# A change to a kernel

A Trainium2 kernel in Tile for eight cores. Each change is traced through the code before it is run; then its result is given, and at the end why.

## The inputs

From the reference program:

~~~python
D_MODEL = 1024
BATCH = 1
SEQ = 1024
DEPTH = 1
POOL_WINDOWS = (2, 4, 8, 16)
POOL_GROUPS = len(POOL_WINDOWS)
POOL_GROUP_DIM = D_MODEL // 8
POOL_WIDTH = POOL_GROUPS * POOL_GROUP_DIM
DN_HEAD_DIM = 128
DN_HEADS = D_MODEL // 128
DN_WIDTH = DN_HEADS * DN_HEAD_DIM
CONV_WIDTH = 4
CHUNK = 64
FFN_HIDDEN = ((8 * D_MODEL // 3) + 127) // 128 * 128
N_SUBLAYERS = 3
RMS_EPS = 1e-6
L2_EPS = 1e-6
MIX_IN_SIZES = (POOL_WIDTH, DN_WIDTH, DN_WIDTH, DN_WIDTH, DN_WIDTH, DN_HEADS, DN_HEADS, D_MODEL, D_MODEL)
MIX_IN_WIDTH = int(sum(MIX_IN_SIZES))
MIX_IN_SPLITS = tuple(int(s) for s in np.cumsum(MIX_IN_SIZES)[:-1])
kernel_name = "hybrid_pool_deltanet_macaron_adaln"
_drawn_inputs = setup_float32
def setup_float32(seed: int = 0) -> dict:
    key = jax.random.key(0)
    ks = jax.random.split(key, 20)
    D, L, F = D_MODEL, DEPTH, FFN_HIDDEN
    def nrm(k, shape, fan_in):
        return jax.random.normal(k, shape, jnp.float32) * fan_in ** -0.5
    x = jax.random.normal(ks[0], (BATCH, SEQ, D), jnp.float32)
    c = jax.random.normal(ks[1], (BATCH, D), jnp.float32)
    ada_w = 0.5 * nrm(ks[2], (L, D, N_SUBLAYERS * 3 * D), D)
    ada_b = 0.01 * jax.random.normal(ks[3], (L, N_SUBLAYERS * 3 * D), jnp.float32)
    norm_g = 1.0 + 0.05 * jax.random.normal(ks[4], (L, N_SUBLAYERS, D), jnp.float32)
    ffn1_w_in = nrm(ks[5], (L, D, 2 * F), D)
    ffn1_w_out = nrm(ks[6], (L, F, D), F)
    ffn2_w_in = nrm(ks[7], (L, D, 2 * F), D)
    ffn2_w_out = nrm(ks[8], (L, F, D), F)
    mix_w_in = nrm(ks[9], (L, D, MIX_IN_WIDTH), D)
    conv_w = nrm(ks[10], (L, CONV_WIDTH, 3 * DN_WIDTH), CONV_WIDTH)
    a_log = jnp.log(jax.random.uniform(ks[11], (L, DN_HEADS), jnp.float32, minval=1.0, maxval=16.0))
    dt = jnp.exp(jax.random.uniform(ks[12], (L, DN_HEADS), jnp.float32,
                                    minval=math.log(1e-3), maxval=math.log(1e-1)))
    dt_bias = dt + jnp.log(-jnp.expm1(-dt))
    dn_norm_g = 1.0 + 0.05 * jax.random.normal(ks[13], (L, DN_HEAD_DIM), jnp.float32)
    pool_w = nrm(ks[14], (L, POOL_GROUPS, POOL_GROUP_DIM, POOL_GROUP_DIM), POOL_GROUP_DIM)
    pool_scale = 1.0 + 0.1 * jax.random.normal(ks[15], (L, POOL_WIDTH), jnp.float32)
    pool_proj = nrm(ks[16], (L, POOL_WIDTH, D), POOL_WIDTH)
    dn_proj = nrm(ks[17], (L, DN_WIDTH, D), DN_WIDTH)
    mix_w_out = nrm(ks[18], (L, D, D), D)
    final_g = 1.0 + 0.05 * jax.random.normal(ks[19], (D,), jnp.float32)
    return {"x": x, "c": c, "ada_w": ada_w, "ada_b": ada_b, "norm_g": norm_g,
            "ffn1_w_in": ffn1_w_in, "ffn1_w_out": ffn1_w_out,
            "ffn2_w_in": ffn2_w_in, "ffn2_w_out": ffn2_w_out,
            "mix_w_in": mix_w_in, "conv_w": conv_w, "a_log": a_log, "dt_bias": dt_bias,
            "dn_norm_g": dn_norm_g, "pool_w": pool_w, "pool_scale": pool_scale,
            "pool_proj": pool_proj, "dn_proj": dn_proj, "mix_w_out": mix_w_out,
            "final_g": final_g}
def setup_float32(seed=0):
    import zlib
    import numpy as np
    out = dict(_drawn_inputs(seed))
    spreads = {}
    factors = {'ada_b': 6.341, 'norm_g': 3.496, 'dn_norm_g': 8.0, 'pool_scale': 3.628}
    for name, (base, spread) in spreads.items():
        noise = np.random.default_rng([zlib.crc32(name.encode()), seed]).standard_normal(out[name].shape)
        drawn = base * np.exp(spread * noise) if base else spread * noise
        out[name] = __import__('jax').numpy.asarray(drawn.astype(out[name].dtype))
    for name, factor in factors.items():
        out[name] = (out[name] * factor).astype(out[name].dtype)
    return out
def setup_inputs():
    return {k: jnp.asarray(v).astype(jnp.bfloat16) for k, v in setup_float32(0).items()}
~~~

## The kernel

This version passes the check below. Parts that the changes do not touch are left out, as marked.

~~~python
import numpy as np
import ml_dtypes
from concourse import mybir
import concourse.bass as bass
AF = mybir.ActivationFunctionType
ALU = mybir.AluOpType
BF = mybir.dt.bfloat16
F32 = mybir.dt.float32
AX = mybir.AxisListType
G8 = [list(range(8))]
ALLC = ("core_a", "core_b", "hbm")
T = 1024
D = 1024
TB = 256
NB = T // TB
NT = TB // 128
HS = 352
MT = [(0, 128), (128, 128), (256, 96)]
# ... lines 19 to 31 left out
def _const_bf():
    p = np.arange(128)
    ident = np.eye(128, dtype=np.float32)
    cols = [ident]
    j = p[:, None]
    i = p[None, :]
    for l in range(7):
        m = ((j >> (l + 1)) == (i >> (l + 1))) & (((j >> l) & 1) == 0) & (((i >> l) & 1) == 1)
        cols.append(m.astype(np.float32))
    return np.concatenate(cols, axis=1).astype(ml_dtypes.bfloat16)
def _const_f32():
    p = np.arange(128)
    ident = np.eye(128, dtype=np.float32)
    upper = (p[:, None] <= p[None, :]).astype(np.float32)
    neg = np.where(p[:, None] <= p[None, :], 0.0, -1e30).astype(np.float32)
    return np.concatenate([ident, upper, neg], axis=1)
def _core_table():
    rows = []
    for r in range(8):
# ... lines 51 to 54 left out
        rows.append(onehot + cont + [1.0 / w] + corr + [0.0] * 4)
    return np.array(rows, dtype=np.float32)
def kernel(tc, ins, outs):
    nc = tc.nc
    out = outs[0]
    mm = nc.tensor.matmul
    from contextlib import ExitStack
    with ExitStack() as es:
        P1 = es.enter_context(tc.tile_pool(name="const", bufs=1))
        PB = es.enter_context(tc.tile_pool(name="blk", bufs=1))
# ... lines 65 to 72 stand in the diff
            return PS.tile([128, 512], F32, name="sml")
        def smlb():
            return PS.tile([128, 1024], BF, name="smlb", tag="sml")
        cbf_d = nc.inline_tensor(_const_bf(), name="cbf_d")
        cf_d = nc.inline_tensor(_const_f32(), name="cf_d")
        ct_d = nc.inline_tensor(_core_table(), name="ct_d")
# ... lines 79 to 146 stand in the diff
        onesf = P1.tile([128, 128], F32, name="onesf")
        onesb = P1.tile([128, 128], BF, name="onesb")
        nc.gpsimd.memset(onesf[:], 1.0)
        nc.gpsimd.memset(onesb[:], 1.0)
        nhalf = P1.tile([128, 8], F32, name="nhalf")
        nc.gpsimd.memset(nhalf[:], -0.5)
        def rsq(dst, src):
            nc.gpsimd.tensor_tensor(dst, src, nhalf[:, 0:src.shape[-1]], ALU.pow)
        strm = [None]
        def exchange(dst, src, kind, pat, st=None):
            with tc.collective(replica_groups=G8, shared_outs=[dst], sems=1, stream=strm[0]) as cc:
# ... lines 158 to 179 stand in the diff
        nc.vector.tensor_copy(rowsT[:], prw[:, 0:96])
        mod = P1.tile([128, 72], F32, name="mod")
        gA = P1.tile([128, 3, 8], F32, name="gA")
        def ada_fin(ar, lo, hi):
            nc.vector.tensor_reduce(mod[:, lo:hi], ar[:].rearrange("p r c -> p c r"), AX.X, ALU.add)
# ... lines 185 to 191 stand in the diff
            return mod[:, s * 24 + k:s * 24 + k + 1]
        ss0 = P1.tile([128, 8], F32, name="ss0")
        rs0 = P1.tile([128, 8], F32, name="rs0")
        h1 = P1.tile([128, 8, T], BF, name="h1")
        xoT = P1.tile([128, T], BF, name="xoT")
        for t in range(8):
            junk = P0.tile([128, 1024], BF, name="junk")
            if t % 2 == 0:
                nc.scalar.activation(junk[:], xn[:, t, :], AF.Square, accum_out=ss0[:, t:t + 1])
            else:
                nc.vector.tensor_tensor_reduce(junk[:], xn[:, t, :], xn[:, t, :], 1.0, 0.0, ALU.mult, ALU.add, ss0[:, t:t + 1])
        for t4 in range(NB):
            tsl = slice(t4 * NT, (t4 + 1) * NT)
            nc.gpsimd.tensor_scalar(rs0[:, tsl], ss0[:, tsl], 1.0 / D, EPS, ALU.mult, ALU.add)
            rsq(rs0[:, tsl], rs0[:, tsl])
            for t in range(t4 * NT, (t4 + 1) * NT):
                nc.vector.tensor_scalar(xn[:, t, :], xn[:, t, :], rs0[:, t:t + 1], None, ALU.mult)
            for k in range(8):
                pt = smlb()
                for tt in range(NT):
                    t = t4 * NT + tt
                    nc.tensor.transpose(pt[:, tt * 128:(tt + 1) * 128], xn[:, t, k * 128:(k + 1) * 128], ident)
                dst = h1[:, k, t4 * TB:(t4 + 1) * TB]
                if k % 2 == 0:
                    nc.vector.tensor_scalar(dst, pt[:, 0:TB], gA[:, 0, k:k + 1], sh(0, k), ALU.mult, ALU.add)
                else:
                    nc.scalar.activation(dst, pt[:, 0:TB], AF.Identity, bias=sh(0, k), scale=gA[:, 0, k:k + 1])
        pxo = smlb()
# ... lines 220 to 238 stand in the diff
        nc.vector.tensor_copy(r2T[:, 0:17], pr2[:, 0:17])
        cdiag = P1.tile([128, 12, 128], BF, name="cdiag")
        for j in range(12):
            nc.vector.tensor_scalar(cdiag[:, j, :], ident, r2T[:, j:j + 1], None, ALU.mult)
        dng = r2T[:, 12:13]
        for g in range(4):
            nc.vector.tensor_scalar(ppj[:, g, :], ppj[:, g, :], r2T[:, 13 + g:14 + g], None, ALU.mult)
        pwT = P0.tile([128, 4, 128], BF, name="pwT")
        ppw = smlb()
        for g in range(4):
            nc.tensor.transpose(ppw[:, g * 128:(g + 1) * 128], plw[:, g, :], ident)
        nc.vector.tensor_copy(pwT[:].rearrange("p g n -> p (g n)"), ppw[:, 0:512])
        wcomb = P1.tile([64, 8, 128], BF, name="wcomb")
        for g2 in range(2):
            pwc = sml()
            for q in range(4):
                r = g2 * 4 + q
                mm(pwc[0:64, q * 128:(q + 1) * 128], lhsT=pwT[:, r // 2, (r % 2) * 64:(r % 2) * 64 + 64], rhs=ppj[:, r // 2, :], start=True, stop=True)
            nc.vector.tensor_copy(wcomb[:, g2 * 4:g2 * 4 + 4, :].rearrange("p g n -> p (g n)"), pwc[0:64, :])
        nalog = P1.tile([128, 1], F32, name="nalog")
        dtb = P1.tile([128, 1], F32, name="dtb")
# ... lines 260 to 272 stand in the diff
            evc[0] += 1
            if evc[0] % 2:
# ... lines 275 to 300 stand in the diff
        MW = TB + 2 * NT
        def send_x(msg):
            sqo = PW.tile([128, TB], BF, name="sqo")
            nc.vector.tensor_tensor(sqo[:], msg[:, 0:TB], msg[:, 0:TB], ALU.mult)
            pq = sml()
            for tt in range(NT):
                mm(pq[:, tt:tt + 1], lhsT=sqo[:, tt * 128:(tt + 1) * 128], rhs=onesb[:, 0:1], start=True, stop=True)
            nc.vector.tensor_copy(msg[:, TB:MW].bitcast(F32), pq[:, 0:NT])
            xa = PL.tile([128, 8, MW], BF, name="xa")
# ... lines 310 to 320 stand in the diff
            nc.vector.tensor_reduce(st[:], xa[:, :, TB:MW].bitcast(F32).rearrange("p r t -> p t r"), AX.X, ALU.add)
            nc.gpsimd.tensor_scalar(st[:], st[:], 1.0 / D, EPS, ALU.mult, ALU.add)
            rsq(st[:], st[:])
            pb = rowbcast(st)
# ... lines 325 to 333 stand in the diff
            def proj(lhs, rows_):
                p = big()
# ... lines 336 to 348 stand in the diff
                for j in range(4):
                    o = t0 + 1 + j
                    mm(p[:, 0:TB], lhsT=cdiag[:, q * 4 + j, :], rhs=qkvr[:, q, o:o + TB], start=(j == 0), stop=(j == 3))
                c_ = PW.tile([128, TB], BF, name="cv%d" % q)
                nc.scalar.activation(c_[:], p[:, 0:TB], AF.Silu)
                cv.append(c_)
# ... lines 355 to 361 stand in the diff
            nc.scalar.activation(sc[:, BETA, :], pbv[:, 0, :], AF.Tanh, scale=0.5)
# ... lines 363 to 377 stand in the diff
            rlast = PW.tile([128, NT], F32, name="rlast")
            nc.vector.tensor_copy(rlast[:], pR[:, 0:TB].rearrange("p (t c) -> p t c", c=128)[:, :, 127])
            nc.vector.tensor_sub(sc[:, EKD, :], rlast[:], sc[:, NGC, :])
            dT = PW.tile([128, TB], F32, name="dT")
            for tt in range(NT):
                nc.vector.scalar_tensor_tensor(dT[:, tt * 128:(tt + 1) * 128], pR[:, tt * 128:(tt + 1) * 128], sc[:, NGC, tt:tt + 1], negm, ALU.subtract, ALU.min)
            DT = PW.tile([128, TB], BF, name="DT")
            eR = PW.tile([128, TB], BF, name="eR")
            eL = PW.tile([128, NT], F32, name="eL")
            nc.scalar.activation(DT[:], dT[:], AF.Exp)
            nc.scalar.activation(eR[:], pR[:, 0:TB], AF.Exp)
            nc.scalar.activation(eL[:], rlast[:], AF.Exp)
            nc.scalar.activation(sc[:, EG, :], sc[:, NGC, :], AF.Exp)
            nc.scalar.activation(sc[:, EKD, :], sc[:, EKD, :], AF.Exp)
            pn = sml()
            for w_, src in ((0, ks), (1, qs)):
                s2 = PW.tile([128, TB], BF, name="s2")
                nc.vector.tensor_tensor(s2[:], src[:], src[:], ALU.mult)
                for tt in range(NT):
                    mm(pn[:, w_ * NT + tt:w_ * NT + tt + 1], lhsT=s2[:, tt * 128:(tt + 1) * 128], rhs=onesb[:, 0:1], start=True, stop=True)
            n2 = PW.tile([128, 2, NT], F32, name="n2")
            nc.vector.tensor_scalar(n2[:].rearrange("p a b -> p (a b)"), pn[:, 0:2 * NT], EPS, None, ALU.add)
            rsq(sc[:, RK, :], n2[:, 0, :])
            rsq(sc[:, RQ, :], n2[:, 1, :])
            nc.vector.tensor_mul(sc[:, BR, :], sc[:, BETA, :], sc[:, RK, :])
            nc.vector.tensor_mul(sc[:, BRR, :], sc[:, BR, :], sc[:, RK, :])
            nc.vector.tensor_mul(sc[:, IRK, :], n2[:, 0, :], sc[:, RK, :])
            nc.vector.tensor_scalar(sc[:, NEK, :], sc[:, EG, :], -1.0, None, ALU.mult)
            nc.vector.tensor_mul(sc[:, KD, :], sc[:, EKD, :], sc[:, RK, :])
# ... lines 407 to 410 left out
            for tt in range(NT):
                nc.tensor.transpose(pv[:, tt * 128:(tt + 1) * 128], vs[:, tt * 128:(tt + 1) * 128], ident)
# ... lines 413 to 415 left out
            for tt in range(NT):
                sl = slice(tt * 128, (tt + 1) * 128)
                nc.scalar.activation(neK[:, tt, :], pk[:, sl], AF.Copy, scale=sc[:, NEK, tt:tt + 1])
                nc.vector.tensor_scalar(kdN[:, tt, :], pk[:, sl], sc[:, KD, tt:tt + 1], None, ALU.mult)
                nc.vector.tensor_scalar(vN[:, tt, :], pv[:, sl], sc[:, IRK, tt:tt + 1], None, ALU.mult)
            qd = PW.tile([128, TB], BF, name="qd")
            nc.vector.tensor_tensor(qd[:], qs[:], eR[:], ALU.mult)
            pKK = sml()
            for tt in range(NT):
                sl = slice(tt * 128, (tt + 1) * 128)
                mm(pKK[:, sl], lhsT=ks[:, sl], rhs=ks[:, sl], start=True, stop=True)
            pKQ = sml()
            for tt in range(NT):
                sl = slice(tt * 128, (tt + 1) * 128)
                mm(pKQ[:, sl], lhsT=ks[:, sl], rhs=qs[:, sl], start=True, stop=True)
            Bm = PW.tile([128, NT, 128], BF, name="Bm")
            KQ = PW.tile([128, NT, 128], BF, name="KQ")
            for tt in range(NT):
                sl = slice(tt * 128, (tt + 1) * 128)
                nc.vector.scalar_tensor_tensor(Bm[:, tt, :], pKK[:, sl], sc[:, BRR, tt:tt + 1], DT[:, sl], ALU.mult, ALU.mult)
                nc.vector.scalar_tensor_tensor(KQ[:, tt, :], pKQ[:, sl], sc[:, RK, tt:tt + 1], DT[:, sl], ALU.mult, ALU.mult)
            def maskd(l, eng):
                ml = PW.tile([128, NT, 128], BF, name="ml")
# ... lines 439 to 471 stand in the diff
            WT = PW.tile([128, NT, 128], BF, name="WT")
            evac(WT[:].rearrange("p a b -> p (a b)"), pW[:, 0:TB])
            pO = big()
            Scur = S_state[0]
            for tt in range(NT):
                sl = slice(tt * 128, (tt + 1) * 128)
                pv_ = sml()
                mm(pv_[:, 0:128], lhsT=Y[:, tt, :], rhs=vN[:, tt, :], start=True, stop=False)
                mm(pv_[:, 0:128], lhsT=WT[:, tt, :], rhs=Scur[:], start=False, stop=True)
                vn = PW.tile([128, 128], BF, name="vn")
                nc.vector.tensor_scalar(vn[:], pv_[:, 0:128], sc[:, BR, tt:tt + 1], None, ALU.mult)
                pS = sml()
                mm(pS[:, 0:128], lhsT=kdN[:, tt, :], rhs=vn[:], start=True, stop=True)
                mm(pO[:, sl], lhsT=Scur[:], rhs=qd[:, sl], start=True, stop=False)
                mm(pO[:, sl], lhsT=vn[:], rhs=KQ[:, tt, :], start=False, stop=True)
                Sn = PW.tile([128, 128], BF, name="Sn")
                nc.vector.scalar_tensor_tensor(Sn[:], Scur[:], eL[:, tt:tt + 1], pS[:, 0:128], ALU.mult, ALU.add)
# ... lines 489 to 491 left out
            nc.scalar.activation(so[:], pO[:, 0:TB], AF.Square)
            pm = sml()
            for tt in range(NT):
                mm(pm[:, tt:tt + 1], lhsT=so[:, tt * 128:(tt + 1) * 128], rhs=onesb[:, 0:1], start=True, stop=True)
            fo = PW.tile([128, NT], F32, name="fo")
            nc.vector.tensor_scalar(sc[:, QSC, :], sc[:, RQ, :], 128.0 ** -0.5, None, ALU.mult)
            nc.vector.tensor_mul(sc[:, TMP, :], sc[:, QSC, :], sc[:, QSC, :])
            nc.vector.tensor_mul(fo[:], sc[:, TMP, :], pm[:, 0:NT])
# ... lines 500 to 508 stand in the diff
            ogm = PW.tile([128, TB], BF, name="ogm")
# ... lines 510 to 516 stand in the diff
            nc.vector.scalar_tensor_tensor(pb_[:, 3:xw], pa[:, 1:xw - 2], ctab[0:64, 8:9], pa[:, 3:xw], ALU.mult, ALU.add)
            nc.vector.scalar_tensor_tensor(pa[:, 7:xw], pb_[:, 3:xw - 4], ctab[0:64, 9:10], pb_[:, 7:xw], ALU.mult, ALU.add)
            nc.vector.scalar_tensor_tensor(pb_[:, 15:xw], pa[:, 7:xw - 8], ctab[0:64, 10:11], pa[:, 15:xw], ALU.mult, ALU.add)
            if b == 0:
                nc.vector.tensor_mul(pb_[:, 16:32], pb_[:, 16:32], ctab[0:64, 12:28])
            pld = PW.tile([64, TB], BF, name="pld")
            nc.vector.scalar_tensor_tensor(pld[:], pb_[:, 16:xw], ctab[0:64, 11:12], base[:, 16:xw], ALU.mult, ALU.subtract)
            pall = PL.tile([64, 8, TB], BF, name="pall")
# ... lines 525 to 533 stand in the diff
                mm(ya[:, 0:TB], lhsT=wcomb[:, r, :], rhs=pall[:, r, :], start=(r == 0), stop=(r == 7))
            m1 = PW.tile([128, TB], BF, name="m1")
            nc.vector.scalar_tensor_tensor(m1[:], tgs[0][:], 1.0, ya[:, 0:TB], ALU.add, ALU.mult)
            exchange(oall[:], ogm[:], "repeat", "R p f -> S p R f")
            yb = big()
            for r in range(8):
                mm(yb[:, 0:TB], lhsT=dnp[:, r, :], rhs=oall[:, r, :], start=(r == 0), stop=(r == 7))
            m2 = PW.tile([128, TB], BF, name="m2")
            nc.vector.scalar_tensor_tensor(m2[:], tgs[1][:], 1.0, yb[:, 0:TB], ALU.add, ALU.mult)
            mg = PW.tile([128, TB], BF, name="mg")
            nc.vector.tensor_add(mg[:], m1[:], m2[:])
            mall = PL.tile([128, 8, TB], BF, name="mall")
            exchange(mall[:], mg[:], "repeat", "R p f -> S p R f")
            px2 = big()
            for r in range(8):
                mm(px2[:, 0:TB], lhsT=mxo[:, r, :], rhs=mall[:, r, :], start=(r == 0), stop=(r == 7))
            x2 = PW.tile([128, MW], BF, name="x2")
# ... lines 551 to 574 stand in the diff
                for r in range(8):
# ... lines 576 to 582 stand in the diff
                nc.scalar.activation(jk[:], py[:, tt * 128:(tt + 1) * 128], AF.Square, accum_out=yss[:, tt:tt + 1])
            yall = PL.tile([128, 8, MW], BF, name="xa")
            exchange(yall[:].bitcast(F32), ym[:].bitcast(F32), "repeat", "R p f -> S p R f")
            st = PW.tile([128, NT], F32, name="st")
            nc.vector.tensor_reduce(st[:], yall[:, :, TB:MW].bitcast(F32).rearrange("p r t -> p t r"), AX.X, ALU.add)
            nc.gpsimd.tensor_scalar(st[:], st[:], 1.0 / D, EPS, ALU.mult, ALU.add)
# ... lines 589 to 593 stand in the diff
~~~

## The check

Each version is built for the chip and then run in the instruction-level simulator with its race detector on. The run must end, and the outputs must be finite and agree with the reference within bounds. A version can fail by a data race, a semaphore race, a deadlock, NaN or inf, wrong values, a read of memory that it has not written, or a refusal by the build. The simulator fills memory that was never written with NaN and refuses most reads of bytes that still belong to an earlier tile. Tile gives a tile its slot at its first write; tiles of one tag take their slots in the order in which the code first writes them, while other ready work may be reordered; a deadlock over slots is found when the kernel is built.

## Change 1, to the kernel above

~~~diff
--- before.py
+++ after.py
@@ -65,8 +65,11 @@
         PW = es.enter_context(tc.tile_pool(name="work", bufs=2))
         es0 = ExitStack()
         P0 = es0.enter_context(tc.tile_pool(name="start", bufs=1))
-        PP = es.enter_context(tc.tile_pool(name="pbig", bufs=5, space=bass.MemoryType.PSUM))
+        PF = es.enter_context(tc.tile_pool(name="pffn", bufs=3, space=bass.MemoryType.PSUM))
+        PP = es.enter_context(tc.tile_pool(name="pmix", bufs=2, space=bass.MemoryType.PSUM))
         PS = es.enter_context(tc.tile_pool(name="psml", bufs=3, space=bass.MemoryType.PSUM))
+        def ffb():
+            return PF.tile([128, 2, 256], F32, name="ffb")
         def big():
             return PP.tile([128, 512], F32, name="big")
         def sml():
@@ -79,68 +82,82 @@
         pid = nc.sync.partition_id()
         rows = P0.tile([128, 128], BF, name="rows")
         rows2 = P0.tile([32, 128], BF, name="rows2")
-        cbf = P1.tile([128, 8 * 128], BF, name="cbf")
+        c1 = P0.tile([1, 128], BF, name="c1")
+        idt = P1.tile([128, 128], BF, name="idt")
+        cbf = P1.tile([128, 7 * 128], BF, name="cbf")
         cf = P1.tile([128, 3 * 128], F32, name="cf")
         ctab = P1.tile([128, 32], F32, name="ctab")
-        adaw = P0.tile([128, 9216], BF, name="adaw")
+        adaw = [P0.tile([128, n], BF, name="adaw%d" % i) for i, n in enumerate((2048, 4096, 3072))]
         xn = P0.tile([128, 8, 1024], BF, name="xn")
         xo = P0.tile([128, 8, 128], BF, name="xo")
         w1i = P1.tile([128, 8, 2, HS], BF, name="w1i")
         w1o = P1.tile([128, 3, 1024], BF, name="w1o")
         w2i = P1.tile([128, 8, 2, HS], BF, name="w2i")
         w2o = P1.tile([128, 3, 1024], BF, name="w2o")
-        wm = P1.tile([128, 8, 6, 128], BF, name="wm")
-        wx = P1.tile([128, 8, 66], BF, name="wx")
+        wm = P1.tile([128, 8, 834], BF, name="wm")
         dnp = P1.tile([128, 8, 128], BF, name="dnp")
         mxo = P1.tile([128, 8, 128], BF, name="mxo")
         ppj = P0.tile([128, 4, 128], BF, name="ppj")
         plw = P0.tile([128, 4, 128], BF, name="plw")
-        fgb = P1.tile([128, 1024], BF, name="fgb")
+        fgo = P1.tile([128, 128], BF, name="fgo")
         hsc = P0.tile([128, 2], BF, name="hsc")
+        SYNC = mybir.DependencyInfo(mybir.DependencyClass.Sync, mybir.DependencyReason.DATA)
+        hist = []
         sq_ = nc.sync.dma_start
         aq_ = nc.scalar.dma_start
-        aq_(out=cbf[:], in_=cbf_d[:, :])
-        aq_(out=adaw[:, 0:2048], in_=ins["ada_w"][0][:, 0:2048])
+        def ld(out, in_, **kw):
+            d = nc.sync.dma_start(out=out, in_=in_, **kw)
+            if len(hist) >= 3:
+                tc.add_manual_dep(d.ins, hist[-3].ins.name, SYNC, reason="paced load")
+            hist.append(d)
+        aq_(out=c1[:], in_=ins["c"][:, :])
+        aq_(out=adaw[0][:], in_=ins["ada_w"][0][:, 0:2048])
         aq_(out=rows[0:72, :], in_=ins["ada_b"][0].rearrange("(a b) -> a b", b=128))
         aq_(out=rows[72:96, :], in_=ins["norm_g"][0].rearrange("s (a b) -> (s a) b", b=128))
-        for t in range(8):
+        sq_(out=idt[:], in_=cbf_d[:, 0:128])
+        for t in range(4):
             sq_(out=xn[:, t, :], in_=ins["x"][0, t * 128:(t + 1) * 128, :])
-        sq_(out=ctab[:], in_=ct_d[bass.ds(pid, 1), :].partition_broadcast(128))
-        wv = ins["ffn1_w_in"][0].rearrange("(k p) n -> p k n", p=128)
-        w1src = [wv[:, :, bass.ds(pid * HS, HS)], wv[:, :, bass.ds(pid * HS + 2816, HS)]]
-        sq_(out=w1i[:, :, 0, :], in_=w1src[0])
-        sq_(out=w1i[:, :, 1, :], in_=w1src[1])
-        aq_(out=cf[:], in_=cf_d[:, :])
-        sq_(out=xo[:], in_=ins["x"][0].rearrange("(t p) n -> p t n", p=128)[:, :, bass.ds(pid * 128, 128)])
-        def load_wo(dst, src):
-            aq_(out=dst[:, 0:2, :], in_=src[0:256, :].rearrange("(m p) n -> p m n", p=128))
-            aq_(out=dst[0:96, 2, :], in_=src[256:352, :])
-        load_wo(w1o, ins["ffn1_w_out"][0])
-        aq_(out=adaw[:, 2048:9216], in_=ins["ada_w"][0][:, 2048:9216])
-        for pt in range(3):
-            sq_(out=rows2[pt * 4:pt * 4 + 4, :], in_=ins["conv_w"][0][:, bass.ds(pid * 128 + pt * 1024, 128)])
-        sq_(out=rows2[12:13, :], in_=ins["dn_norm_g"][:, :])
-        sq_(out=rows2[13:17, :], in_=ins["pool_scale"][0].rearrange("(a b) -> a b", b=128))
-        sq_(out=hsc[:, 0:1], in_=ins["a_log"][0:1, 0:1].partition_broadcast(128))
-        sq_(out=hsc[:, 1:2], in_=ins["dt_bias"][0:1, 0:1].partition_broadcast(128))
-        mwv = ins["mix_w_in"][0].rearrange("(k p) n -> p k n", p=128)
-        for q, off in enumerate([512, 1536, 2560, 3584, 4624, 5648]):
-            sq_(out=wm[:, :, q, :], in_=mwv[:, :, bass.ds(pid * 128 + off, 128)])
-        sq_(out=wx[:, :, 0:64], in_=mwv[:, :, bass.ds(pid * 64, 64)])
-        sq_(out=wx[:, :, 64:65], in_=mwv[:, :, bass.ds(pid + 4608, 1)], allow_slow_non_contiguous=True)
-        sq_(out=wx[:, :, 65:66], in_=mwv[:, :, bass.ds(pid + 4616, 1)], allow_slow_non_contiguous=True)
-        aq_(out=plw[:], in_=ins["pool_w"][0].rearrange("g c d -> c g d"))
-        aq_(out=ppj[:], in_=ins["pool_proj"][0].rearrange("(g d) n -> d g n", d=128))
-        aq_(out=dnp[:], in_=ins["dn_proj"][0].rearrange("(k p) n -> p k n", p=128))
-        aq_(out=mxo[:], in_=ins["mix_w_out"][0].rearrange("(k p) n -> p k n", p=128))
-        w2v = ins["ffn2_w_in"][0].rearrange("(k p) n -> p k n", p=128)
-        sq_(out=w2i[:, :, 0, :], in_=w2v[:, :, bass.ds(pid * HS, HS)])
-        sq_(out=w2i[:, :, 1, :], in_=w2v[:, :, bass.ds(pid * HS + 2816, HS)])
-        load_wo(w2o, ins["ffn2_w_out"][0])
-        aq_(out=fgb[:], in_=ins["final_g"][:].unsqueeze(0).partition_broadcast(128))
-        ident = cbf[:, 0:128]
+        def loads():
+            wv = ins["ffn1_w_in"][0].rearrange("(k p) n -> p k n", p=128)
+            ld(w1i[:, :, 0, :], wv[:, :, bass.ds(pid * HS, HS)])
+            ld(w1i[:, :, 1, :], wv[:, :, bass.ds(pid * HS + 2816, HS)])
+            for t in range(4, 8):
+                ld(xn[:, t, :], ins["x"][0, t * 128:(t + 1) * 128, :])
+            def load_wo(dst, src):
+                ld(dst[:, 0:2, :], src[0:256, :].rearrange("(m p) n -> p m n", p=128))
+                ld(dst[0:96, 2, :], src[256:352, :])
+            load_wo(w1o, ins["ffn1_w_out"][0])
+            ld(ctab[:], ct_d[bass.ds(pid, 1), :].partition_broadcast(128))
+            ld(xo[:], ins["x"][0].rearrange("(t p) n -> p t n", p=128)[:, :, bass.ds(pid * 128, 128)])
+            ld(adaw[1][:, 0:2048], ins["ada_w"][0][:, 2048:4096])
+            ld(adaw[1][:, 2048:4096], ins["ada_w"][0][:, 4096:6144])
+            mwv = ins["mix_w_in"][0].rearrange("(k p) n -> p k n", p=128)
+            ld(wm[:, :, 768:832], mwv[:, :, bass.ds(pid * 64, 64)])
+            ld(wm[:, :, 832:833], mwv[:, :, bass.ds(pid + 4608, 1)], allow_slow_non_contiguous=True)
+            ld(wm[:, :, 833:834], mwv[:, :, bass.ds(pid + 4616, 1)], allow_slow_non_contiguous=True)
+            for q, off in ((1, 1536), (0, 512), (2, 2560), (3, 3584), (4, 4624), (5, 5648)):
+                ld(wm[:, :, q * 128:(q + 1) * 128], mwv[:, :, bass.ds(pid * 128 + off, 128)])
+            for pt in range(3):
+                ld(rows2[pt * 4:pt * 4 + 4, :], ins["conv_w"][0][:, bass.ds(pid * 128 + pt * 1024, 128)])
+            ld(rows2[12:13, :], ins["dn_norm_g"][:, :])
+            ld(rows2[13:17, :], ins["pool_scale"][0].rearrange("(a b) -> a b", b=128))
+            ld(hsc[:, 0:1], ins["a_log"][0:1, 0:1].partition_broadcast(128))
+            ld(hsc[:, 1:2], ins["dt_bias"][0:1, 0:1].partition_broadcast(128))
+            ld(cf[:], cf_d[:, :])
+            ld(cbf[:], cbf_d[:, 128:1024])
+            ld(plw[:], ins["pool_w"][0].rearrange("g c d -> c g d"))
+            ld(ppj[:], ins["pool_proj"][0].rearrange("(g d) n -> d g n", d=128))
+            ld(dnp[:], ins["dn_proj"][0].rearrange("(k p) n -> p k n", p=128))
+            ld(mxo[:], ins["mix_w_out"][0].rearrange("(k p) n -> p k n", p=128))
+            ld(adaw[2][:], ins["ada_w"][0][:, 6144:9216])
+            w2v = ins["ffn2_w_in"][0].rearrange("(k p) n -> p k n", p=128)
+            ld(w2i[:, :, 0, :], w2v[:, :, bass.ds(pid * HS, HS)])
+            ld(w2i[:, :, 1, :], w2v[:, :, bass.ds(pid * HS + 2816, HS)])
+            load_wo(w2o, ins["ffn2_w_out"][0])
+            ld(fgo[:], ins["final_g"][bass.ds(pid * 128, 128)].unsqueeze(0).partition_broadcast(128))
+        ident = idt[:]
         def lmask(l):
-            return cbf[:, 128 * (l + 1):128 * (l + 2)]
+            return cbf[:, 128 * l:128 * (l + 1)]
         identf = cf[:, 0:128]
         upperf = cf[:, 128:256]
         negm = cf[:, 256:384]
@@ -158,22 +175,21 @@
                 (recv,) = cc.sems
                 inc = cc.remote_dma_broadcast_einops(dst, src, remote_sem=recv, **{kind: pat})
                 cc.wait_inc(recv, inc, acquire=[dst])
+                return cc.last_trigger
         csil = P1.tile([128, 1], BF, name="csil")
-        c1 = P0.tile([1, 128], BF, name="c1")
-        aq_(out=c1[:], in_=ins["c"][:, :])
         pc = smlb()
         nc.tensor.transpose(pc[:, 0:1], c1[:], ident[0:1, 0:1])
         nc.scalar.activation(csil[:], pc[:, 0:1], AF.Silu)
-        def ada_part(lo, hi, nm):
+        def ada_part(aw, lo, hi, nm):
             n = hi - lo
             pa = sml()
             for j in range(n):
-                mm(pa[:, j:j + 1], lhsT=adaw[:, (lo + j) * 128:(lo + j + 1) * 128], rhs=csil[:], start=True, stop=True)
+                mm(pa[:, j:j + 1], lhsT=aw[:, j * 128:(j + 1) * 128], rhs=csil[:], start=True, stop=True)
             am = P0.tile([128, n], F32, name="am" + nm)
             nc.vector.tensor_copy(am[:], pa[:, 0:n])
             ar = P0.tile([128, 8, n], F32, name="ar" + nm)
-            exchange(ar[:], am[:], "repeat", "R p f -> S p R f")
-            return ar
+            trig = exchange(ar[:], am[:], "repeat", "R p f -> S p R f")
+            return ar, trig
         prw = smlb()
         nc.tensor.transpose(prw[:, 0:96], rows[0:96, :], ident[0:96, 0:96])
         rowsT = P1.tile([128, 96], F32, name="rowsT")
@@ -185,7 +201,9 @@
             nc.vector.tensor_add(mod[:, lo:hi], mod[:, lo:hi], rowsT[:, lo:hi])
         def mk_gA(s):
             nc.vector.scalar_tensor_tensor(gA[:, s, :], mod[:, s * 24 + 8:s * 24 + 16], 1.0, rowsT[:, 72 + 8 * s:80 + 8 * s], ALU.add, ALU.mult)
-        ar0 = ada_part(0, 16, "0")
+        ar0, trig0 = ada_part(adaw[0], 0, 16, "0")
+        hist.extend([trig0] * 3)
+        loads()
         ada_fin(ar0, 0, 16)
         mk_gA(0)
         def sh(s, k):
@@ -220,19 +238,35 @@
         for t in range(8):
             nc.tensor.transpose(pxo[:, t * 128:(t + 1) * 128], xo[:, t, :], ident)
         nc.vector.tensor_copy(xoT[:], pxo[:])
-        ar1 = ada_part(16, 72, "1")
-        ada_fin(ar1, 16, 72)
-        mk_gA(1)
-        mk_gA(2)
         hg = P1.tile([128, 3], F32, name="hg")
         tmp8 = P1.tile([128, 8], F32, name="tmp8")
-        for s in range(3):
+        shb = P1.tile([128, 2, 8], BF, name="shb")
+        dg = P1.tile([128, 2, 128], BF, name="dg")
+        def own_gate(s):
             nc.vector.tensor_mul(tmp8[:], mod[:, s * 24 + 16:s * 24 + 24], ctab[:, 0:8])
             nc.vector.tensor_reduce(hg[:, s:s + 1], tmp8[:], AX.X, ALU.add)
-        nc.vector.tensor_scalar(hg[:], hg[:], 0.5, None, ALU.mult)
-        dg = P1.tile([128, 2, 128], BF, name="dg")
+            nc.vector.tensor_scalar(hg[:, s:s + 1], hg[:, s:s + 1], 0.5, None, ALU.mult)
+        def fold(w, tiles, s, nm):
+            nc.vector.tensor_copy(shb[:, s - 1, :], mod[:, s * 24:s * 24 + 8])
+            pb = sml()
+            for j, (o, n) in enumerate(tiles):
+                for k in range(8):
+                    mm(pb[0:n, j:j + 1], lhsT=w[:, k, o:o + n], rhs=shb[:, s - 1, k:k + 1], start=(k == 0), stop=(k == 7))
+            bi = P1.tile([128, 2, len(tiles)], F32, name="bias" + nm)
+            for j, (o, n) in enumerate(tiles):
+                nc.vector.tensor_copy(bi[0:n, 0, j:j + 1], pb[0:n, j:j + 1])
+                nc.vector.tensor_scalar(bi[0:n, 1, j:j + 1], pb[0:n, j:j + 1], 0.5, None, ALU.mult)
+            for k in range(8):
+                nc.vector.tensor_scalar(w[:, k, :], w[:, k, :], gA[:, s, k:k + 1], None, ALU.mult)
+            return bi
+        ar1, _ = ada_part(adaw[1], 16, 48, "1")
+        ada_fin(ar1, 16, 48)
+        mk_gA(1)
+        own_gate(0)
+        own_gate(1)
+        MIXT = [(q * 128, 128) for q in range(6)] + [(768, 66)]
+        FFT = [(u * HS + m0, mn) for u in range(2) for m0, mn in MT]
         nc.vector.tensor_scalar(dg[:, 0, :], ident, hg[:, 0:1], None, ALU.mult)
-        nc.vector.tensor_scalar(dg[:, 1, :], ident, hg[:, 2:3], None, ALU.mult)
         pr2 = smlb()
         nc.tensor.transpose(pr2[:, 0:17], rows2[0:17, :], ident[0:17, 0:17])
         r2T = P1.tile([128, 18], F32, name="r2T")
@@ -260,13 +294,20 @@
         nc.scalar.activation(nalog[:], hsc[:, 0:1], AF.Exp)
         nc.vector.tensor_scalar(nalog[:], nalog[:], -1.0, None, ALU.mult)
         nc.vector.tensor_copy(dtb[:], hsc[:, 1:2])
+        bm = fold(wm, MIXT, 1, "m")
+        ar2, _ = ada_part(adaw[2], 48, 72, "2")
+        ada_fin(ar2, 48, 72)
+        mk_gA(2)
+        own_gate(2)
+        nc.vector.tensor_scalar(dg[:, 1, :], ident, hg[:, 2:3], None, ALU.mult)
+        b2 = fold(w2i[:].rearrange("p k u n -> p k (u n)"), FFT, 2, "f")
         es0.close()
         PL = es.enter_context(tc.tile_pool(name="late", bufs=2, reuse_waits="tile"))
         S = P1.tile([128, 128], BF, name="S")
         nc.gpsimd.memset(S[:], 0.0)
         qkvr = P1.tile([128, 3, T + 4], BF, name="qkvr")
         nc.gpsimd.memset(qkvr[:, :, 0:4], 0.0)
-        xpT = P1.tile([64, T + 16], F32, name="xpT")
+        xpT = P1.tile([66, T + 16], F32, name="xpT")
         nc.gpsimd.memset(xpT[:, 0:16], 0.0)
         evc = [0]
         def evac(dst, src):
@@ -275,26 +316,30 @@
                 nc.vector.tensor_copy(dst, src)
             else:
                 nc.scalar.activation(dst, src, AF.Copy)
-        def ffn_hidden(h, wi):
+        def ffn_hidden(h, wi, bias):
             act = PW.tile([128, 3, TB], BF, name="act")
             for m, (m0, mn) in enumerate(MT):
-                pg = big()
-                for k in range(8):
-                    mm(pg[0:mn, 0:TB], lhsT=wi[:, k, 0, m0:m0 + mn], rhs=h[:, k, :], start=(k == 0), stop=(k == 7))
-                pu = big()
-                for k in range(8):
-                    mm(pu[0:mn, 0:TB], lhsT=wi[:, k, 1, m0:m0 + mn], rhs=h[:, k, :], start=(k == 0), stop=(k == 7))
+                p = ffb()
+                for u in range(2):
+                    for k in range(8):
+                        mm(p[0:mn, u, 0:TB], lhsT=wi[:, k, u, m0:m0 + mn], rhs=h[:, k, :], start=(k == 0), stop=(k == 7))
                 sg = PW.tile([128, TB], BF, name="sg")
-                nc.scalar.activation(sg[0:mn, :], pg[0:mn, 0:TB], AF.Silu)
-                nc.vector.tensor_tensor(act[0:mn, m, :], sg[0:mn, :], pu[0:mn, 0:TB], ALU.mult)
+                if bias is None:
+                    nc.scalar.activation(sg[0:mn, :], p[0:mn, 0, 0:TB], AF.Silu)
+                    nc.vector.tensor_tensor(act[0:mn, m, :], sg[0:mn, :], p[0:mn, 1, 0:TB], ALU.mult)
+                else:
+                    nc.scalar.activation(sg[0:mn, :], p[0:mn, 0, 0:TB], AF.Silu, bias=bias[0:mn, 0, m:m + 1])
+                    nc.vector.scalar_tensor_tensor(act[0:mn, m, :], p[0:mn, 1, 0:TB], bias[0:mn, 0, 3 + m:4 + m], sg[0:mn, :], ALU.add, ALU.mult)
             return act
-        def ffn_out(act, wo, b, nm):
+        def ffn_out(act, wo):
             ai = PW.tile([128, 8, TB], BF, name="a2i")
-            for s in range(8):
-                po = big()
-                for m, (m0, mn) in enumerate(MT):
-                    mm(po[:, 0:TB], lhsT=wo[0:mn, m, s * 128:(s + 1) * 128], rhs=act[0:mn, m, :], start=(m == 0), stop=(m == 2))
-                evac(ai[:, s, :], po[:, 0:TB])
+            for s2 in range(4):
+                po = ffb()
+                for u in range(2):
+                    s_ = s2 * 2 + u
+                    for m, (m0, mn) in enumerate(MT):
+                        mm(po[:, u, 0:TB], lhsT=wo[0:mn, m, s_ * 128:(s_ + 1) * 128], rhs=act[0:mn, m, :], start=(m == 0), stop=(m == 2))
+                evac(ai[:, s2 * 2:s2 * 2 + 2, :], po[:])
             ao = PW.tile([128, 8, TB], BF, name="a2o")
             exchange(ao[:], ai[:], "rearrange", "R p S f -> S p R f")
             return ao
@@ -310,11 +355,9 @@
             exchange(xa[:].bitcast(F32), msg[:].bitcast(F32), "repeat", "R p f -> S p R f")
             return xa
         def rowbcast(vec):
-            dgt = PW.tile([128, NT, 128], F32, name="dgt")
-            for tt in range(NT):
-                nc.vector.tensor_scalar(dgt[:, tt, :], identf, vec[:, tt:tt + 1], None, ALU.mult)
             pb = sml()
-            mm(pb[:, 0:TB], lhsT=onesf[:], rhs=dgt[:].rearrange("p a b -> p (a b)"), start=True, stop=True)
+            for tt in range(NT):
+                mm(pb[:, tt * 128:(tt + 1) * 128], lhsT=vec[:, tt:tt + 1].broadcast_to([128, 128]), rhs=identf, start=True, stop=True)
             return pb
         def norm_mod(xa, s):
             st = PW.tile([128, NT], F32, name="st")
@@ -325,9 +368,9 @@
             rb = PW.tile([128, TB], BF, name="rb")
             nc.scalar.activation(rb[:], pb[:, 0:TB], AF.Copy)
             h = PL.tile([128, 8, TB], BF, name="hx")
-            for k in range(8):
-                nc.vector.tensor_tensor(h[:, k, :], xa[:, k, 0:TB], rb[:], ALU.mult)
-                nc.vector.tensor_scalar(h[:, k, :], h[:, k, :], gA[:, s, k:k + 1], sh(s, k), ALU.mult, ALU.add)
+            for k4 in range(2):
+                ks_ = slice(k4 * 4, k4 * 4 + 4)
+                nc.vector.tensor_tensor(h[:, ks_, :], xa[:, ks_, 0:TB], rb[:].unsqueeze(1).broadcast_to([128, 4, TB]), ALU.mult)
             return h
         def mixer(b, h, x1):
             t0 = b * TB
@@ -336,13 +379,15 @@
                 for k in range(8):
                     mm(p[0:rows_, 0:TB], lhsT=lhs(k), rhs=h[:, k, :], start=(k == 0), stop=(k == 7))
                 return p
-            px = proj(lambda k: wx[:, k, :], 66)
-            nc.vector.tensor_copy(xpT[:, 16 + t0:16 + t0 + TB], px[0:64, 0:TB])
-            ba = PW.tile([128, TB], F32, name="ba")
-            nc.scalar.activation(ba[64:66, :], px[64:66, 0:TB], AF.Copy)
-            for q in range(3):
-                p = proj(lambda k: wm[:, k, q, :], 128)
-                evac(qkvr[:, q, 4 + t0:4 + t0 + TB], p[:, 0:TB])
+            px = proj(lambda k: wm[:, k, 768:834], 66)
+            nc.vector.tensor_scalar(xpT[:, 16 + t0:16 + t0 + TB], px[0:66, 0:TB], bm[0:66, 0, 6:7], None, ALU.add)
+            for q in (1, 0, 2):
+                p = proj(lambda k: wm[:, k, q * 128:(q + 1) * 128], 128)
+                dst = qkvr[:, q, 4 + t0:4 + t0 + TB]
+                if q == 1:
+                    nc.vector.tensor_scalar(dst, p[:, 0:TB], bm[:, 0, q:q + 1], None, ALU.add)
+                else:
+                    nc.scalar.activation(dst, p[:, 0:TB], AF.Identity, bias=bm[:, 0, q:q + 1])
             cv = []
             for q in (1, 0, 2):
                 p = big()
@@ -355,7 +400,7 @@
             ks, qs, vs = cv
             pba = sml()
             for tt in range(NT):
-                nc.tensor.transpose(pba[:, 2 * tt:2 * tt + 2], ba[64:66, tt * 128:(tt + 1) * 128], identf[64:66, 64:66])
+                nc.tensor.transpose(pba[:, 2 * tt:2 * tt + 2], xpT[64:66, 16 + t0 + tt * 128:16 + t0 + (tt + 1) * 128], identf[64:66, 64:66])
             sc = PW.tile([128, 16, NT], F32, name="sc")
             pbv = pba[:, 0:2 * NT].rearrange("p (t c) -> p c t", c=2)
             BETA, AX_, SP, GG, RK, RQ, BR, BRR, IRK, EG, EKD, NEK, KD, TMP, QSC, NGC = range(16)
@@ -363,15 +408,14 @@
             nc.vector.tensor_scalar(sc[:, BETA, :], sc[:, BETA, :], 1.0, 0.5, ALU.add, ALU.mult)
             nc.vector.tensor_scalar(sc[:, AX_, :], pbv[:, 1, :], dtb[:, 0:1], None, ALU.add)
             nc.vector.scalar_tensor_tensor(sc[:, TMP, :], sc[:, AX_, :], -1.0, sc[:, AX_, :], ALU.mult, ALU.max)
+            nc.scalar.preload_act_table_set("natural_log_exp_and_others")
             nc.scalar.activation(sc[:, SP, :], sc[:, TMP, :], AF.Exp, scale=-1.0)
             nc.scalar.activation(sc[:, SP, :], sc[:, SP, :], AF.Ln, bias=1.0)
             nc.vector.scalar_tensor_tensor(sc[:, SP, :], sc[:, AX_, :], 0.0, sc[:, SP, :], ALU.max, ALU.add)
             nc.vector.tensor_scalar(sc[:, GG, :], sc[:, SP, :], nalog[:, 0:1], None, ALU.mult)
-            gu = PW.tile([128, NT, 128], F32, name="gu")
-            for tt in range(NT):
-                nc.vector.tensor_scalar(gu[:, tt, :], upperf, sc[:, GG, tt:tt + 1], None, ALU.mult)
             pR = sml()
-            mm(pR[:, 0:TB], lhsT=onesf[:], rhs=gu[:].rearrange("p a b -> p (a b)"), start=True, stop=True)
+            for tt in range(NT):
+                mm(pR[:, tt * 128:(tt + 1) * 128], lhsT=sc[:, GG, tt:tt + 1].broadcast_to([128, 128]), rhs=upperf, start=True, stop=True)
             pG = sml()
             mm(pG[:, 0:NT], lhsT=upperf, rhs=sc[:, GG, :], start=True, stop=True)
             nc.vector.tensor_copy(sc[:, NGC, :], pG[:, 0:NT])
@@ -439,33 +483,30 @@
                 eng.tensor_tensor(ml[:], Bm[:], lmask(l).unsqueeze(1).broadcast_to([128, NT, 128]), ALU.mult)
                 return ml
             m0_ = maskd(0, nc.vector)
-            Y = PW.tile([128, NT, 128], BF, name="Y")
-            X = PW.tile([128, NT, 128], BF, name="X")
-            nc.vector.tensor_tensor(Y[:], ident.unsqueeze(1).broadcast_to([128, NT, 128]), m0_[:], ALU.subtract)
+            XY = PW.tile([128, 2, NT, 128], BF, name="XY")
+            nc.vector.tensor_tensor(XY[:, 0], ident.unsqueeze(1).broadcast_to([128, NT, 128]), m0_[:], ALU.subtract)
             pX = smlb()
             for tt in range(NT):
-                nc.tensor.transpose(pX[:, tt * 128:(tt + 1) * 128], Y[:, tt, :], ident)
-            evac(X[:].rearrange("p a b -> p (a b)"), pX[:, 0:TB])
+                nc.tensor.transpose(pX[:, tt * 128:(tt + 1) * 128], XY[:, 0, tt, :], ident)
+            nc.scalar.activation(XY[:, 1].rearrange("p a b -> p (a b)"), pX[:, 0:TB], AF.Copy)
             for l in range(1, 7):
                 ml = maskd(l, nc.gpsimd)
                 pQ = sml()
                 for tt in range(NT):
-                    mm(pQ[:, tt * 128:(tt + 1) * 128], lhsT=ml[:, tt, :], rhs=X[:, tt, :], start=True, stop=True)
+                    mm(pQ[:, tt * 128:(tt + 1) * 128], lhsT=ml[:, tt, :], rhs=XY[:, 1, tt, :], start=True, stop=True)
                 Q = PW.tile([128, NT, 128], BF, name="Q")
                 nc.scalar.activation(Q[:].rearrange("p a b -> p (a b)"), pQ[:, 0:TB], AF.Copy)
-                pY = sml()
+                pXY = sml()
+                nw = 2 if l < 6 else 1
                 for tt in range(NT):
-                    mm(pY[:, tt * 128:(tt + 1) * 128], lhsT=Q[:, tt, :], rhs=Y[:, tt, :], start=True, stop=True)
-                Yn = PW.tile([128, NT, 128], BF, name="Y")
+                    mm(pXY[:, tt * 128:(tt + 1) * 128], lhsT=Q[:, tt, :], rhs=XY[:, 0, tt, :], start=True, stop=True)
                 if l < 6:
-                    pX2 = sml()
                     for tt in range(NT):
-                        mm(pX2[:, tt * 128:(tt + 1) * 128], lhsT=Y[:, tt, :], rhs=Q[:, tt, :], start=True, stop=True)
-                    Xn = PW.tile([128, NT, 128], BF, name="X")
-                    nc.vector.tensor_tensor(Xn[:].rearrange("p a b -> p (a b)"), X[:].rearrange("p a b -> p (a b)"), pX2[:, 0:TB], ALU.subtract)
-                    X = Xn
-                nc.vector.tensor_tensor(Yn[:].rearrange("p a b -> p (a b)"), Y[:].rearrange("p a b -> p (a b)"), pY[:, 0:TB], ALU.subtract)
-                Y = Yn
+                        mm(pXY[:, TB + tt * 128:TB + (tt + 1) * 128], lhsT=XY[:, 0, tt, :], rhs=Q[:, tt, :], start=True, stop=True)
+                XYn = PW.tile([128, 2, NT, 128], BF, name="XY")
+                nc.vector.tensor_tensor(XYn[:, 0:nw].rearrange("p w a b -> p (w a b)"), XY[:, 0:nw].rearrange("p w a b -> p (w a b)"), pXY[:, 0:nw * TB], ALU.subtract)
+                XY = XYn
+            Y = XY[:, 0]
             pW = sml()
             for tt in range(NT):
                 mm(pW[:, tt * 128:(tt + 1) * 128], lhsT=neK[:, tt, :], rhs=Y[:, tt, :], start=True, stop=True)
@@ -500,9 +541,9 @@
             nc.gpsimd.tensor_scalar(fo[:], fo[:], 1.0 / 128, EPS, ALU.mult, ALU.add)
             rsq(fo[:], fo[:])
             nc.vector.tensor_mul(fo[:], fo[:], sc[:, QSC, :])
-            pz = proj(lambda k: wm[:, k, 3, :], 128)
+            pz = proj(lambda k: wm[:, k, 384:512], 128)
             zs = PW.tile([128, TB], BF, name="zs")
-            nc.scalar.activation(zs[:], pz[:, 0:TB], AF.Silu)
+            nc.scalar.activation(zs[:], pz[:, 0:TB], AF.Silu, bias=bm[:, 0, 3:4])
             og = PW.tile([128, TB], BF, name="og")
             nc.vector.scalar_tensor_tensor(og[:], pO[:, 0:TB], dng, zs[:], ALU.mult, ALU.mult)
             pf = rowbcast(fo)
@@ -510,7 +551,7 @@
             nc.vector.tensor_tensor(ogm[:], og[:], pf[:, 0:TB], ALU.mult)
             oall = PL.tile([128, 8, TB], BF, name="oall")
             xw = 16 + TB
-            base = xpT[:, t0:t0 + xw]
+            base = xpT[0:64, t0:t0 + xw]
             pa = PB.tile([64, 16 + TB], F32, name="pa")
             pb_ = PB.tile([64, 16 + TB], F32, name="pb_")
             nc.vector.tensor_tensor(pa[:, 1:xw], base[:, 1:xw], base[:, 0:xw - 1], ALU.add)
@@ -525,9 +566,9 @@
             exchange(pall[:], pld[:], "repeat", "R p f -> S p R f")
             tgs = []
             for q in (4, 5):
-                pg = proj(lambda k: wm[:, k, q, :], 128)
+                pg = proj(lambda k: wm[:, k, q * 128:(q + 1) * 128], 128)
                 tg = PW.tile([128, TB], BF, name="tg%d" % q)
-                nc.scalar.activation(tg[:], pg[:, 0:TB], AF.Tanh, scale=0.5)
+                nc.scalar.activation(tg[:], pg[:, 0:TB], AF.Tanh, scale=0.5, bias=bm[:, 1, q:q + 1])
                 tgs.append(tg)
             ya = big()
             for r in range(8):
@@ -551,24 +592,26 @@
             nc.vector.scalar_tensor_tensor(x2[:, 0:TB], px2[:, 0:TB], hg[:, 1:2], x1[:, 0:TB], ALU.mult, ALU.add)
             return x2
         S_state = [S]
-        for b in range(NB):
-            strm[0] = "blk%d" % b
+        def stage_a(b):
             t0 = b * TB
-            act = ffn_hidden(h1[:, :, t0:t0 + TB], w1i)
-            ao = ffn_out(act, w1o, b, "1")
+            act = ffn_hidden(h1[:, :, t0:t0 + TB], w1i, None)
+            ao = ffn_out(act, w1o)
             px1 = big()
             for r in range(8):
                 mm(px1[:, 0:TB], lhsT=dg[:, 0, :], rhs=ao[:, r, :], start=(r == 0), stop=False)
             mm(px1[:, 0:TB], lhsT=ident, rhs=xoT[:, t0:t0 + TB], start=False, stop=True)
-            x1 = PW.tile([128, MW], BF, name="x1")
+            x1 = PW.tile([128, MW], BF, name="x1", bufs=3)
             evac(x1[:, 0:TB], px1[:, 0:TB])
-            xa = send_x(x1)
+            return x1, send_x(x1)
+        def stage_b(b, x1, xa):
             h2 = norm_mod(xa, 1)
             x2 = mixer(b, h2, x1)
-            xa2 = send_x(x2)
+            return x2, send_x(x2)
+        def stage_c(b, x2, xa2):
+            t0 = b * TB
             h3 = norm_mod(xa2, 2)
-            act = ffn_hidden(h3[:], w2i)
-            ao = ffn_out(act, w2o, b, "2")
+            act = ffn_hidden(h3[:], w2i, b2)
+            ao = ffn_out(act, w2o)
             py = big()
             for tt in range(NT):
                 sl = slice(tt * 128, (tt + 1) * 128)
@@ -576,7 +619,7 @@
                     mm(py[:, sl], lhsT=ao[:, r, sl], rhs=dg[:, 1, :], start=(r == 0), stop=False)
                 mm(py[:, sl], lhsT=x2[:, sl], rhs=ident, start=False, stop=True)
             ym = PW.tile([128, MW], BF, name="ym")
-            evac(ym[:, 0:TB], py[:, 0:TB])
+            nc.vector.tensor_tensor(ym[:, 0:TB].rearrange("p (t d) -> p t d", d=128), py[:, 0:TB].rearrange("p (t d) -> p t d", d=128), fgo[:].unsqueeze(1).broadcast_to([128, NT, 128]), ALU.mult)
             jk = PW.tile([128, 128], BF, name="jk")
             yss = ym[:, TB:MW].bitcast(F32)
             for tt in range(NT):
@@ -589,5 +632,16 @@
             rsq(st[:], st[:])
             for tt in range(NT):
                 fo_ = PW.tile([128, 8, 128], BF, name="fin")
-                nc.vector.scalar_tensor_tensor(fo_[:], yall[:, :, tt * 128:(tt + 1) * 128], st[:, tt:tt + 1], fgb[:].rearrange("p (r d) -> p r d", d=128), ALU.mult, ALU.mult)
+                nc.vector.tensor_scalar(fo_[:], yall[:, :, tt * 128:(tt + 1) * 128], st[:, tt:tt + 1], None, ALU.mult)
                 nc.sync.dma_start(out=out[0, t0 + tt * 128:t0 + (tt + 1) * 128, :], in_=fo_[:].rearrange("p r d -> p (r d)"))
+        ra, rb_ = {}, {}
+        def run(st, b):
+            strm[0] = "blk%d" % b
+            if st == "a":
+                ra[b] = stage_a(b)
+            elif st == "b":
+                rb_[b] = stage_b(b, *ra[b])
+            else:
+                stage_c(b, *rb_[b])
+        for st, b in (("a", 0), ("a", 1), ("b", 0), ("a", 2), ("b", 1), ("c", 0), ("a", 3), ("b", 2), ("c", 1), ("b", 3), ("c", 2), ("c", 3)):
+            run(st, b)
~~~

### Trace

1. Hunks in order.
- PSUM pools become PF 3, PP 2 and PS 3 banks, with `ffb()` as [128, 2, 256] F32.
- Constants split into `idt` and `cbf`; `adaw` becomes three tiles; `wm` absorbs `wx`; `fgb` becomes `fgo`. Loads go through `ld`, with a dependency on `hist[-3]`.
- `exchange` returns `cc.last_trigger`; `ada_part` runs in three pieces.
- `fold` makes biases and scales `wm` and `w2i` in place.
- `xpT` grows to 66 partitions and `ba` goes.
- FFN gate and up halves share a bank.
- `rowbcast` and `pR` use a stride-0 stationary operand.
- `norm_mod` only multiplies by `rb`.
- X and Y merge into `XY`.
- `x1` gets `bufs=3`; the block loop becomes stages a, b, c, interleaved over blocks.
- `fgo` is applied before the last exchange.

2. PSUM space. 3 + 2 + 3 = 8 banks. `ffb` is 2 × 256 × 4 = 2048 bytes, one bank. In it the u=0 group runs k=0..7 to its stop, then u=1 starts. The PSUM page of the Trainium skill says a start clears written bits and leaves data; the u=0 sum is already complete, so it survives. `ffn_out` does the same with m=0..2. `fold` uses columns 0..6 of one bank, each finished before the next start. No group is open across another's start.

3. Loads. Which reads come before `loads()`? `c1`, `adaw[0]`, `rows` and `ident`; each has its DMA earlier. `xn`, `ctab`, `cf`, `cbf`, `wm` and `w2i` are read only after the call. `hist` starts with three copies of `trig0`, so the first three loads wait for the first exchange's trigger, and load 4 waits for load 1. No load is needed for that trigger, so the chain has a start. What object `last_trigger` is lies outside the printed lines.

4. `fold`. Is the bias taken before the weights are scaled? `lhsT=w[:, k, o:o + n]` with `shb` precedes `w[:, k, :] ... gA[:, s, k:k + 1]`, so the bias is the unscaled weight times the shift, and h·gA moves into the weights. `FFT` gives j = u*3 + m, matching `bias[0:mn, 0, m:m + 1]` and `3 + m`. Tile 6 of `MIXT` writes rows 0..65, and `bm[0:66, 0, 6:7]` reads those. Tanh takes `bm[:, 1, q:q + 1]`, the halved bias, beside `scale=0.5`. The algebra holds.

5. `xpT` rows 64 and 65 are written by the 66-row `tensor_scalar` before the transposes with `identf[64:66, 64:66]`; the pool branch takes `xpT[0:64, ...]`. Both readers find written bytes.

6. `rowbcast`: the sum over p of vec[p]·identf[p, j] is vec[j] in each row. `pR`: the sum of GG[p]·upper[p, j] is the running sum. Values match the removed forms. A stationary free step of 0 stays within the tile; the Trainium skill does not forbid it.

7. `XY`: at l=1..5, nw=2 and `pXY[:, 0:512]` fills a bank; at l=6, nw=1 reads columns 0..255, the only ones written. `XYn` slot 1 is then unwritten and only `XY[:, 0]` is read.

8. PP with two banks. In the mixer `pO` is held until `og`, which needs `zs` from `pz`, in the second bank. The next `big` waits for `og`'s read. `ya`, `yb` and `px2` follow singly. No cycle.

9. Slots of `x1`, three. a0, a1 and a2 take them; a3's reuses block 0's, last read in b0's `x2` line. Free in time.

10. Tag `xa`, in PL with `bufs=2` and no override. Writers: `send_x` in stage a, `send_x` in stage b, and `yall`, also `name="xa"`, in stage c. The old loop kept one block in flight. The new order is a0 a1 b0 a2 b1 c0 a3 b2 c1 b3 c2 c3, so first writes are #0 a0, #1 a1, #2 b0, #3 a2, #4 b1, #5 c0's `yall`, #6 a3, #7 b2, and so on. Last readers: #0 in b0's `norm_mod`, #1 in b1's, #2 in c0's, #3 in b2's, #4 in c1's. Does each writer find a slot?

11. #2: #0 is released by b0's own `norm_mod`. #3: #1 and #2 are held, and the earliest release is b1's `norm_mod`, later in the code. Reordering may help here: after #3, a2 writes nothing, and b1's `norm_mod` first-writes `st`, `pb`, `rb` and `hx`, none queued behind #3 in its tag. It runs, frees #1, and #3 proceeds.

12. #4: #2 and #3 are held. c0's `norm_mod` must free #2. Its `st` follows b1's `st`; its `pb` follows b1's `pq`, which precedes the #4 exchange; `hx` takes b0's old slot. It also runs ahead. #4 proceeds.

13. #5, `yall` of c0: #3 (block 2's x1 message) and #4 (block 1's x2 message) are held. #3 is freed only by b2's `norm_mod`, #4 only by c1's, both later in the code. Can either run ahead? Each begins `st = PW.tile([128, NT], F32, name="st")` followed by `tensor_reduce(st[:], xa[:, :, TB:MW]...)`. But c0 itself, after its exchange, has `st = PW.tile([128, NT], F32, name="st")` and `tensor_reduce(st[:], yall[...])`. The tag is the same, and tiles of one tag are first written in code order.

14. So c0's last `st` waits for `yall` to be filled. `yall` waits for a slot from #3 or #4. #3 waits for b2's reduce, which first-writes a later `st`; #4 waits for c1's reduce, later still. Both sit behind c0's last `st`. The two `st` slots do not matter, since first-write order blocks, not their number. a3's message is #6 and queues behind #5, so it frees nothing. The circle closes.

15. Another exit? Could c0's `yall` take its slot before #3 or #4? No, the `xa` order is code order as well. Could #3 be released without the reduce into `st`? No: that reduce is one of its readers, and `rb` depends on `st` in turn. The different `stream` names leave slots untouched.

16. Remaining places. In the tail, `py` is read by VectorE for `ym` and by ScalarE for `yss`; one bank, and Tile orders the pair. The sum of squares uses `py` without `fgo`, as the norm needs. SBUF shrinks: `fgb`, `dgt`, `gu` and `ba` leave, while `x1` adds one 520-byte slot.

17. Weighing: arithmetic, PSUM groups and load order hold up. The fault is the two-slot `xa` tag under three interleaved stages, tied to `st` order at c0. It is certain on every schedule that respects per-tag first-write order, and would be met when slots are assigned in the build. The main doubt is whether a builder check of an unfamiliar call comes earlier. The forecast is a deadlock over slots.

Verdict before the run: it deadlocks (chance of passing: 5 in 100).

### Result

The version deadlocked.

~~~text
concourse.bass_interp.DeadlockException: Deadlock detected!
Tile xa_1997 (needed by I-1998, InstRemoteDMABroadcastHostgenTriggerAnt from kernel.py::174) is waiting for a slot of tag 'xa' (without tag= or offset=, a tile's tag is its name) of pool 'late' (bufs=2); all of that tag's slots are held by xa_1465, xa_1857.
If the tiles on a line above must be live at the same time, raise bufs= for their tag or give some of them another tag.
Core 0, ins I-2000, InstRemoteDMABroadcastHostgenTriggerAnt from kernel.py::176 deadlocked waiting for instruction I-1998, InstRemoteDMABroadcastHostgenTriggerAnt from kernel.py::174 to complete in instruction I-2000
Core 0, ins I-2001, InstRemoteWaitInc from kernel.py::177 deadlocked waiting for instruction I-2000, InstRemoteDMABroadcastHostgenTriggerAnt from kernel.py::176 to complete in instruction I-2001
Core 0, ins I-2001, InstRemoteWaitInc from kernel.py::177 deadlocked waiting for instruction I-1998, InstRemoteDMABroadcastHostgenTriggerAnt from kernel.py::174 to start in instruction I-2001
Core 0, ins I-2003, InstTensorReduce from kernel.py::630 deadlocked waiting for instruction I-2001, InstRemoteWaitInc from kernel.py::177 to complete in instruction I-2003
Core 0, ins I-2004, InstTensorScalarPtr from kernel.py::631 deadlocked waiting for instruction I-2003, InstTensorReduce from kernel.py::630 to complete in instruction I-2004
Core 0, ins I-2005, InstTensorTensor from kernel.py::171 deadlocked waiting for instruction I-2004, InstTensorScalarPtr from kernel.py::631 to complete in instruction I-2005
Core 0, ins I-2007, InstTensorScalarPtr from kernel.py::635 deadlocked waiting for instruction I-2001, InstRemoteWaitInc from kernel.py::177 to complete in instruction I-2007
Core 0, ins I-2007, InstTensorScalarPtr from kernel.py::635 deadlocked waiting for instruction I-2005, InstTensorTensor from kernel.py::171 to complete in instruction I-2007
[cut]
~~~

## Trying a fix

Step 13, with step 14's circle, found it. xa_1997 is c0's yall; xa_1465 and xa_1857 are #3 and #4, and line 630 reduces into c0's last st. The tag must hold three messages, so both of its creators need bufs=3. The message is cut.

~~~diff
--- before.py
+++ after.py
@@ -352,5 +352,5 @@
                 mm(pq[:, tt:tt + 1], lhsT=sqo[:, tt * 128:(tt + 1) * 128], rhs=onesb[:, 0:1], start=True, stop=True)
             nc.vector.tensor_copy(msg[:, TB:MW].bitcast(F32), pq[:, 0:NT])
-            xa = PL.tile([128, 8, MW], BF, name="xa")
+            xa = PL.tile([128, 8, MW], BF, name="xa", bufs=3)
             exchange(xa[:].bitcast(F32), msg[:].bitcast(F32), "repeat", "R p f -> S p R f")
             return xa
@@ -625,5 +625,5 @@
             for tt in range(NT):
                 nc.scalar.activation(jk[:], py[:, tt * 128:(tt + 1) * 128], AF.Square, accum_out=yss[:, tt:tt + 1])
-            yall = PL.tile([128, 8, MW], BF, name="xa")
+            yall = PL.tile([128, 8, MW], BF, name="xa", bufs=3)
             exchange(yall[:].bitcast(F32), ym[:].bitcast(F32), "repeat", "R p f -> S p R f")
             st = PW.tile([128, NT], F32, name="st")
~~~

With three slots every xa write finds one released by work earlier in code order: #5 takes #2's, #6 #0's successor's neighbour once c0's yall is read, #8 #4's after c1's norm_mod. The extra slot costs 4160 bytes per partition, less than fgb, dgt, gu and ba gave back. Remaining risks are a race in slot reuse across streams and wrong values in the folded or restructured arithmetic, which the deadlock would have hidden. Passing is likelier than not. Chance of passing: 77 in 100.

The patched version passed the check.

The run confirms the slot cycle as the fault and the third slot as its cure for the check; the patched version was not run on a chip. It keeps the interleaving and gives up 4160 bytes per partition. No run tested `bufs=3` on one line alone, so "both of its creators need bufs=3" is not proven. "#6 #0's successor's neighbour" is wrong: #6 takes the slot of #5, which #5 had from #2.

## Why change 1 failed

The deciding rule is stated with the check: tiles of one tag are first written in the order in which the code writes them. A reader cannot run ahead to free a slot when its own output tile comes, within that tile's tag, after a tile that itself waits for the stalled writer. Here the readers' `st` comes after c0's last `st`, and that one waits for `yall`. Before the change, each `xa` tile was read for the last time before the next one was written, so two slots sufficed. The change's interleaving took that away.

On a chip. The build stops while the instructions are being ordered, so no program exists and nothing reaches a chip.

The trace in hindsight. The forecast of a deadlock was right, and by the real cause. Steps 13 and 14 decided it.

Step 8 is false in "The next `big` waits for `og`'s read": with two banks, `zs`'s read releases the bank of `pz`, so the next `big` need not wait for `og`. No cycle follows either way.

Step 3 left `last_trigger` open, and step 6 gave no evidence that the build accepts a stationary operand with a free step of 0. The patched version keeps both and passed, which settles them for the build and the simulator only. No second fault showed.

To carry over. When a sequential block loop becomes interleaved stages, list the first writes and last reads of every shared tag in the new order, and check that each writer finds a slot whose last reader does not itself have to wait for that writer, whether through data or through the first-write order of any tag.
